# A change to a kernel

A Trainium2 kernel in Tile. Each change is traced through the code before it is run; then its result is given, and at the end why.

## The inputs

From the reference program:

~~~python
D_MODEL = 1024
BATCH = 1
SEQ = 4096
DEPTH = 1
N_MIXERS = 4
N_MEM = 256
MIX_WIDTH = D_MODEL
XATTN_HEADS = 4
XATTN_HEAD_DIM = 64
XATTN_WIDTH = XATTN_HEADS * XATTN_HEAD_DIM
TOK_WIDTH = MIX_WIDTH - XATTN_WIDTH
GMLP_CHUNK = 128
GMLP_HEAD_DIM = 128
GMLP_HEADS = TOK_WIDTH // GMLP_HEAD_DIM
HGRN_HEAD_DIM = 128
HGRN_HEADS = TOK_WIDTH // HGRN_HEAD_DIM
HGRN_CHUNK = 16
POOL_WINDOWS = (2, 4, 8, 16)
POOL_GROUP = TOK_WIDTH // len(POOL_WINDOWS)
LRU_HEAD_DIM = 128
LRU_HEADS = TOK_WIDTH // LRU_HEAD_DIM
CONV_WIDTH = 4
LRU_C = 8.0
ALPHA = (2 * DEPTH) ** 0.25
BETA = (8 * DEPTH) ** -0.25
LN_EPS = 1e-5
RMS_EPS = 1e-6
IN_WIDTH_A = 2 * TOK_WIDTH + XATTN_WIDTH + MIX_WIDTH
IN_WIDTH_B = 3 * TOK_WIDTH + XATTN_WIDTH + MIX_WIDTH
IN_WIDTH_C = TOK_WIDTH + XATTN_WIDTH + MIX_WIDTH
IN_WIDTH_D = TOK_WIDTH + XATTN_WIDTH + MIX_WIDTH
kernel_name = 'hybrid_gmlp_hgrn2_pool_rglru_trunk'
_drawn_inputs = setup_inputs
def setup_inputs(seed: int = 0) -> dict:
    key = jax.random.key(seed)
    ks = jax.random.split(key, 24)
    f32 = jnp.float32
    def nrm(k, shape, scale):
        return jax.random.normal(k, shape, f32) * scale
    nA, nB, nC, nD = n_of_kind(0), n_of_kind(1), n_of_kind(2), n_of_kind(3)
    u = jax.random.uniform(ks[22], (nD, TOK_WIDTH), f32, minval=0.9, maxval=0.999)
    s = u ** (1.0 / LRU_C)
    return {
        'x': nrm(ks[0], (BATCH, SEQ, D_MODEL), 1.0),
        'mem': nrm(ks[1], (BATCH, N_MEM, D_MODEL), 1.0),
        'mem_kv_w': nrm(ks[2], (D_MODEL, 2 * XATTN_WIDTH), D_MODEL ** -0.5),
        'ln_g': 1.0 + nrm(ks[3], (DEPTH, D_MODEL), 0.02),
        'ln_b': nrm(ks[4], (DEPTH, D_MODEL), 0.02),
        'w_out': nrm(ks[5], (DEPTH, MIX_WIDTH, D_MODEL), BETA * MIX_WIDTH ** -0.5),
        'hgrn_lb_logits': 1.0 + nrm(ks[6], (DEPTH, TOK_WIDTH), 0.1),
        'a_w_in': nrm(ks[7], (nA, D_MODEL, IN_WIDTH_A), D_MODEL ** -0.5),
        'a_w_s': nrm(ks[8], (nA, GMLP_HEADS, GMLP_CHUNK, GMLP_CHUNK), GMLP_CHUNK ** -0.5),
        'a_b_s': 1.0 + nrm(ks[9], (nA, GMLP_HEADS, GMLP_CHUNK), 0.02),
        'b_w_in': nrm(ks[10], (nB, D_MODEL, IN_WIDTH_B), D_MODEL ** -0.5),
        'b_norm_g': 1.0 + nrm(ks[11], (nB, TOK_WIDTH), 0.02),
        'c_w_in': nrm(ks[12], (nC, D_MODEL, IN_WIDTH_C), D_MODEL ** -0.5),
        'c_w_pool': nrm(ks[13], (nC, len(POOL_WINDOWS), POOL_GROUP, POOL_GROUP), POOL_GROUP ** -0.5),
        'c_scale': 1.0 + nrm(ks[14], (nC, TOK_WIDTH), 0.02),
        'd_w_in': nrm(ks[15], (nD, D_MODEL, IN_WIDTH_D), D_MODEL ** -0.5),
        'd_conv_w': nrm(ks[16], (nD, CONV_WIDTH, TOK_WIDTH), CONV_WIDTH ** -0.5),
        'd_conv_b': nrm(ks[17], (nD, TOK_WIDTH), 0.02),
        'd_w_gx': nrm(ks[18], (nD, LRU_HEADS, LRU_HEAD_DIM, LRU_HEAD_DIM), LRU_HEAD_DIM ** -0.5),
        'd_b_gx': nrm(ks[19], (nD, LRU_HEADS, LRU_HEAD_DIM), 0.02),
        'd_w_ga': nrm(ks[20], (nD, LRU_HEADS, LRU_HEAD_DIM, LRU_HEAD_DIM), LRU_HEAD_DIM ** -0.5),
        'd_b_ga': nrm(ks[21], (nD, LRU_HEADS, LRU_HEAD_DIM), 0.02),
        'd_a_param': jnp.log(s) - jnp.log1p(-s),
    }
def setup_inputs(seed=0):
    import zlib
    import numpy as np
    out = dict(_drawn_inputs(seed))
    spreads = {}
    factors = {'mem': 3.781, 'mem_kv_w': 3.664, 'ln_g': 3.0, 'ln_b': 2.876, 'a_b_s': 8.0}
    for name, (base, spread) in spreads.items():
        noise = np.random.default_rng([zlib.crc32(name.encode()), seed]).standard_normal(out[name].shape)
        drawn = base * np.exp(spread * noise) if base else spread * noise
        out[name] = __import__('jax').numpy.asarray(drawn.astype(out[name].dtype))
    for name, factor in factors.items():
        out[name] = (out[name] * factor).astype(out[name].dtype)
    return out
~~~

## The kernel

This version passes the check below.

~~~python
from contextlib import ExitStack
import concourse.bass as bass
import concourse.tile as tile
from concourse import mybir
from concourse._compat import with_exitstack
F32 = mybir.dt.float32
F32R = mybir.dt.float32r
AF = mybir.ActivationFunctionType
ALU = mybir.AluOpType
AX = mybir.AxisListType
P = 128
T = 4096
D = 1024
KD = D // P
KH = KD // 2
TOK = 768
XW = 256
NH = 6
HEADS = 4
HD = 64
M = 256
TB = 256
NB = T // TB
EPS = 1e-5
ALPHA = 2.0 ** 0.25
SCALE = HD ** -0.5
WIDTH = (512, 512, 384, 512)
SLICE0 = (0, 4, 8, 11)
SLOT = 4096
@with_exitstack
def trunk_kernel(ctx, tc, xT, x, memT, w_kv, wl, wsT, bsT, ln_g, ln_b, out):
    nc = tc.nc
    const = ctx.enter_context(tc.tile_pool(name="const", bufs=1))
    ringp = ctx.enter_context(tc.tile_pool(name="ringp", bufs=9))
    stagep = ctx.enter_context(tc.tile_pool(name="stagep", bufs=3))
    dram = ctx.enter_context(tc.tile_pool(name="dram", bufs=1, space=bass.MemoryType.DRAM))
    def f(ap):
        return ap.bitcast(F32)
    arena = const.tile([P, 8 * SLOT], F32R, name="arena")
    mhalf = const.tile([P, NH], F32, name="mhalf")
    nc.vector.memset(mhalf, -0.5)
    def ring():
        return ringp.tile([P, 2, KH, P], F32R, name="xc", tag="xc")
    def raw_tile():
        return stagep.tile([P, KH, 2 * P], F32, name="raw", tag="raw", bufs=3)
    def sum_tile():
        return stagep.tile([P, KH, P], F32, name="sums", tag="sums", bufs=3)
    def cs_tile():
        return stagep.tile([P, 512], F32, name="cs", tag="cs", bufs=6)
    def split(hi, lo, src):
        nc.scalar.copy(hi, src)
        nc.vector.tensor_tensor(lo, src, f(hi), op=ALU.subtract)
    def x_parts(r0, r1):
        a11, a21 = r0[:, :, :P], r0[:, :, P:]
        a12, a22 = r1[:, :, :P], r1[:, :, P:]
        s1, s2, s3, s4 = (sum_tile() for _ in range(4))
        tt = nc.gpsimd.tensor_tensor
        yield a11
        tt(s1, a21, a22, op=ALU.add)
        tt(s2, s1, a11, op=ALU.subtract)
        yield s2
        yield s1
        yield a12
        tt(s3, a11, a21, op=ALU.subtract)
        yield s3
        tt(s4, a12, s2, op=ALU.subtract)
        yield s4
        yield a22
    def w_parts(r0, r1):
        b11, b12 = r0[:, :, :P], r0[:, :, P:]
        b21, b22 = r1[:, :, :P], r1[:, :, P:]
        t1, t2, t3, t4 = (sum_tile() for _ in range(4))
        tt = nc.gpsimd.tensor_tensor
        yield b11
        tt(t1, b12, b11, op=ALU.subtract)
        tt(t2, b22, t1, op=ALU.subtract)
        yield t2
        yield t1
        yield b21
        tt(t3, b22, b12, op=ALU.subtract)
        yield t3
        yield b22
        tt(t4, b21, t2, op=ALU.subtract)
        yield t4
    def load_pair(src0, src1):
        r0, r1 = raw_tile(), raw_tile()
        nc.sync.dma_start(r0, src0)
        nc.sync.dma_start(r1, src1)
        return r0, r1
    def parts_of(src, make):
        tiles = []
        for part in make(*load_pair(src[:, :KH, :], src[:, KH:, :])):
            t = ring()
            split(t[:, 0], t[:, 1], part)
            tiles.append(t)
        return tiles
    def view(off, n):
        return arena[:, off:off + 2 * KH * n].rearrange("p (h k n) -> p h k n", h=2, k=KH)
    w_d = [None] + [[dram.tile([P, 2, KH, WIDTH[g]], F32, name=f"wd{g}_{i}") for i in range(7)]
                    for g in range(1, 4)]
    places = [
        [i * SLOT for i in range(7)],
        [7 * SLOT] + [i * SLOT for i in range(6)],
        [6 * SLOT, 6 * SLOT + 3072] + [i * 3072 for i in range(5)],
        [28672 - 4096, 28672, 0, 4096, 8192, 12288 + 4096, 12288 + 8192],
    ]
    places[3] = [24576 - 1024, 28672 - 1024, 0, 4096, 8192, 12288, 16384]
    def first_weights():
        for j in range(WIDTH[0] // P):
            js = slice(j * P, (j + 1) * P)
            for i, part in enumerate(w_parts(*load_pair(wl[SLICE0[0] + j, 0], wl[SLICE0[0] + j, 1]))):
                w = view(places[0][i], WIDTH[0])
                split(w[:, 0, :, js], w[:, 1, :, js], part)
    def prepare_slice(n):
        g = max(i for i in range(4) if SLICE0[i] <= n)
        j = n - SLICE0[g]
        js = slice(j * P, (j + 1) * P)
        for i, part in enumerate(w_parts(*load_pair(wl[n, 0], wl[n, 1]))):
            t = ring()
            split(t[:, 0], t[:, 1], part)
            nc.sync.dma_start(w_d[g][i][:, :, :, js], f(t))
    def weights(g, load=True):
        ws = [view(o, WIDTH[g]) for o in places[g]]
        if load:
            for w, d in zip(ws, w_d[g]):
                nc.sync.dma_start(f(w), d)
        return ws
    def product(acc, t, w, first):
        for k in range(KH):
            for i, (a, b) in enumerate(((0, 0), (0, 1), (1, 0))):
                nc.tensor.matmul(acc, t[:, a, k, :], w[:, b, k, :], start=first and k == 0 and i == 0,
                                 stop=k == KH - 1 and i == 2, skip_group_check=True)
    def gemm(psum, xs, ws, n, done):
        def acc(name):
            return psum.tile([P, 512], F32, name=name, tag="acc")[:, :n]
        def cs():
            return cs_tile()[:, :n]
        ax = acc("accx")
        product(ax, xs[0], ws[0], True)
        s1 = cs()
        nc.scalar.copy(s1, ax)
        aw = acc("accw")
        product(aw, xs[1], ws[1], True)
        u2 = cs()
        nc.vector.tensor_tensor(u2, aw, s1, op=ALU.add)
        aq = acc("accq")
        product(aq, xs[2], ws[2], True)
        s5 = cs()
        nc.scalar.copy(s5, aq)
        nc.gpsimd.tensor_tensor(s5, s5, s1, op=ALU.add)
        product(ax, xs[3], ws[3], False)
        done(0, 0, ax)
        product(aw, xs[4], ws[4], False)
        nc.vector.tensor_tensor(s5, aw, s5, op=ALU.add)
        done(1, 1, s5)
        product(aq, xs[5], ws[5], False)
        nc.vector.tensor_tensor(u2, aq, u2, op=ALU.add)
        done(0, 1, u2)
        product(aw, xs[6], ws[6], False)
        nc.vector.tensor_tensor(s1, aw, s1, op=ALU.add)
        done(1, 0, s1)
    def transposed(dst, src, c):
        nc.vector.transpose(dst[:, :, c, :], src)
    z1_d = [dram.tile([P, 2, TOK], F32, name=f"z1d{b}") for b in range(NB)]
    q_d = [dram.tile([HEADS, P, TB], F32, name=f"qd{b}") for b in range(NB)]
    gx_d = [dram.tile([2, P, TB], F32, name=f"gxd{b}") for b in range(NB)]
    z_d = [dram.tile([KD, P, TB], F32, name=f"zd{b}") for b in range(NB)]
    x_d = [[dram.tile([P, 2, KH, P], F32, name=f"xd{b}_{i}") for i in range(7)] for b in range(NB)]
    p_d = [dram.tile([2 * HEADS, P, TB], F32, name=f"pd{i}") for i in range(2)]
    def scatter(dst, src):
        dv = dst.rearrange("k (j i) (q s) -> q i (k j) s", j=4, q=4)
        for q in range(4):
            nc.sync.dma_start(dv[q], src[q * 32:(q + 1) * 32].rearrange("i j c t -> i j (c t)"))
    for g in range(2):
        with tc.tile_pool(name=f"mix{g}", bufs=1) as pool, \
                tc.tile_pool(name=f"acc{g}", bufs=6, space=bass.MemoryType.PSUM) as psum, \
                tc.tile_pool(name=f"oth{g}", bufs=2, space=bass.MemoryType.PSUM) as psum2:
            bs = pool.tile([P, NH], F32, name="bs")
            wm = pool.tile([P, 2, 3, P], F32R, name="wm")
            if g == 0:
                first_weights()
            nxt = parts_of(xT[0], x_parts)
            ws = weights(g, load=g > 0)
            nc.sync.dma_start(bs, bsT)
            wraw = pool.tile([P, 3, P], F32, name="wraw", tag="vg")
            nc.sync.dma_start(wraw, wsT[:, 3 * g:3 * g + 3, :])
            nc.gpsimd.affine_select(out=wraw, in_=wraw, pattern=[[0, 3], [1, P]], compare_op=ALU.is_ge,
                                    fill=0.0, base=0, channel_multiplier=-1)
            split(wm[:, 0], wm[:, 1], wraw)
            for b in range(NB):
                xs = nxt
                if g == 1:
                    for i, t in enumerate(xs):
                        nc.sync.dma_start(x_d[b][i], f(t))
                if b + 1 < NB:
                    nxt = parts_of(xT[b + 1], x_parts)
                if g == 0 and b % 2 == 1 and b // 2 < 7:
                    prepare_slice(SLICE0[1] + b // 2)
                elif g == 1 and b % 4 == 1:
                    prepare_slice(SLICE0[3] + b // 4)
                vg = pool.tile([P, 3, 2, P], F32, name="vg", tag="vg")
                u = pool.tile([P, 2, 3 * P], F32, name="u", bufs=2)
                if g == 0:
                    qq = pool.tile([P, 2, HEADS, 2, HD], F32, name="qq")
                    qt = pool.tile([P, 16, 2, 32], F32, name="qt")
                else:
                    gt = pool.tile([P, 8, 2, 32], F32, name="gt")
                def done(i, j, ap):
                    if j == 0:
                        nc.scalar.activation(vg[:, :, i, :], ap[:, :3 * P].rearrange("p (g c) -> p g c", g=3),
                                             AF.Gelu_apprx_tanh)
                    else:
                        nc.scalar.activation(u[:, i, :], ap[:, :3 * P], AF.Gelu_apprx_tanh)
                    rest = ap[:, 3 * P:]
                    if g == 0:
                        rest = rest.rearrange("p (h d) -> p h d", h=2)
                        hi, lo = (qq[:, i, 2 * j:2 * j + 2, a, :] for a in range(2))
                        nc.scalar.copy(hi.bitcast(F32R), rest)
                        nc.vector.tensor_tensor(lo.bitcast(F32R), rest, hi, op=ALU.subtract)
                    else:
                        transposed(gt[:, 4 * j:4 * j + 4], rest, i)
                gemm(psum, xs, ws, 512, done)
                if g == 0:
                    for c in range(2):
                        transposed(qt, qq[:, c].rearrange("p h a d -> p (h a d)"), c)
                    dv = q_d[b].rearrange("h (j i) (c q t) -> c q i (h j) t", j=4, c=2, q=4)
                    for c in range(2):
                        for q in range(4):
                            nc.sync.dma_start(dv[c, q], qt[q * 32:(q + 1) * 32, :, c, :])
                else:
                    scatter(gx_d[b], gt)
                st = pool.tile([P, 3, 2, 6], F32, name="st", bufs=2)
                mv = pool.tile([P, 3, 2, 2], F32, name="mv", bufs=2)
                rs = pool.tile([P, 3, 2], F32, name="rs", bufs=2)
                nm = pool.tile([P, 3, 2], F32, name="nm", bufs=2)
                for c in range(2):
                    for h in range(3):
                        nc.vector.bn_stats(st[:, h, c, :], vg[:, h, c, :])
                for c in range(2):
                    for h in range(3):
                        nc.vector.bn_aggr(mv[:, h, c, :], st[:, h, c, :])
                nc.vector.tensor_scalar(rs, mv[:, :, :, 1], EPS, None, op0=ALU.add)
                nc.gpsimd.tensor_tensor(rs, rs, mhalf.rearrange("p (h c) -> p h c", c=2), op=ALU.pow)
                nc.vector.scalar_tensor_tensor(nm, mv[:, :, :, 0], -1.0, rs, op0=ALU.mult, op1=ALU.mult)
                for c in range(2):
                    for h in range(3):
                        nc.scalar.activation(vg[:, h, c, :], vg[:, h, c, :], AF.Identity,
                                             bias=nm[:, h, c:c + 1], scale=rs[:, h, c:c + 1])
                vn = pool.tile([P, 2, 3, 2, P], F32R, name="vn")
                split(vn[:, 0], vn[:, 1], vg)
                for h in range(3):
                    ps = psum2.tile([P, 2, P], F32, name="mixed", tag="oth")
                    for i, (a, v) in enumerate(((0, 0), (0, 1), (1, 0))):
                        nc.tensor.matmul(ps, wm[:, a, h, :], vn[:, v, h, :, :], start=i == 0, stop=i == 2)
                    hs = slice(h * P, (h + 1) * P)
                    nc.vector.scalar_tensor_tensor(u[:, :, hs], ps, bs[:, 3 * g + h:3 * g + h + 1], u[:, :, hs],
                                                   op0=ALU.add, op1=ALU.mult)
                nc.sync.dma_start(z1_d[b][:, :, 3 * g * P:3 * (g + 1) * P], u)
    with tc.tile_pool(name="att", bufs=1) as pool, \
            tc.tile_pool(name="acc2", bufs=5, space=bass.MemoryType.PSUM) as psum, \
            tc.tile_pool(name="oth2", bufs=3, space=bass.MemoryType.PSUM) as psum2:
        base = 5 * 3072
        def region(n):
            nonlocal base
            base += n
            return arena[:, base - n:base]
        kst = region(2048).rearrange("p (a h m) -> p a h m", a=2, h=HEADS)
        vst = region(1024).rearrange("p (a h d) -> p a h d", a=2, h=HEADS)
        pT = region(4096).rearrange("p (a j t) -> p a j t", a=2, j=2 * HEADS)
        qss = [region(1024).rearrange("p (h t) -> p h t", h=HEADS) for _ in range(2)]
        def oth(name):
            return psum2.tile([P, 2, TB], F32, name=name, tag="oth")
        def load_x(b):
            tiles = []
            for d in x_d[b]:
                t = ring()
                nc.sync.dma_start(f(t), d)
                tiles.append(t)
            return tiles
        def memory():
            pk, pv = oth("pk"), oth("pv")
            for h in range(4):
                mr, w0 = raw_tile(), raw_tile()
                mrv = mr[:, :2, :]
                nc.sync.dma_start(mrv, memT[:, 2 * h:2 * h + 2, :])
                wv = w0.rearrange("p (k a) c -> p k (a c)", k=2)
                nc.sync.dma_start(wv, w_kv.rearrange("(k p) c -> p k c", p=P)[:, 2 * h:2 * h + 2, :])
                mt = ring().rearrange("p h k c -> p h (k c)").rearrange("p h (k m) -> p h k m", k=2)
                split(mt[:, 0], mt[:, 1], mrv)
                for kk in range(2):
                    k = 2 * h + kk
                    wt = ring().rearrange("p h k c -> p h (k c)")
                    split(wt[:, 0], wt[:, 1], wv[:, kk, :])
                    for j in range(2):
                        for i, (a, b) in enumerate(((0, 0), (0, 1), (1, 0))):
                            nc.tensor.matmul(pk[:, j, :], wt[:, a, j * P:(j + 1) * P], mt[:, b, kk, :],
                                             start=k == 0 and i == 0 and j == 0, stop=k == KD - 1 and i == 2,
                                             skip_group_check=True)
                    for j in range(2):
                        for i, (a, b) in enumerate(((0, 0), (0, 1), (1, 0))):
                            nc.tensor.matmul(pv[:, j, :], mt[:, a, kk, j * P:(j + 1) * P], wt[:, b, 2 * P:],
                                             start=k == 0 and i == 0 and j == 0, stop=k == KD - 1 and i == 2,
                                             skip_group_check=True)
            for h in range(HEADS):
                hp, j = divmod(h, 2)
                s = slice(j * HD, (j + 1) * HD)
                o = slice((1 - j) * HD, (2 - j) * HD)
                split(kst[s, 0, h], kst[s, 1, h], pk[s, hp, :])
                nc.vector.tensor_copy(kst[o, 0, h], f(kst[s, 0, h]))
                nc.vector.tensor_copy(kst[o, 1, h], f(kst[s, 1, h]))
            for mh in range(2):
                for h in range(HEADS):
                    e = h % 2
                    split(vst[:, mh, h, e * HD:(e + 1) * HD], vst[:, mh, h, (1 - e) * HD:(2 - e) * HD],
                          pv[:, mh, h * HD:(h + 1) * HD])
        def scores(b):
            qs = qss[b % 2]
            nc.sync.dma_start(f(qs), q_d[b].rearrange("h p t -> p h t"))
            pts = [raw_tile().rearrange("p k c -> p (k c)").rearrange("p (j c t) -> p j c t", j=16, c=2)
                   for _ in range(2)]
            for c in range(2):
                for hp in range(2):
                    ps = oth("sc")
                    for e in range(2):
                        for i in range(2):
                            nc.tensor.matmul(ps[:, e, :], qs[:, 2 * hp + e, c * P:(c + 1) * P], kst[:, i, 2 * hp + e, :],
                                             start=i == 0, stop=i == 1)
                    nm = pool.tile([P, 2], F32, name="nm", bufs=2)
                    sm = pool.tile([P, 2], F32, name="sm", bufs=2)
                    nc.vector.tensor_reduce(nm, ps, axis=AX.X, op=ALU.max)
                    nc.vector.tensor_scalar(nm, nm, -SCALE, None, op0=ALU.mult)
                    p = sum_tile().rearrange("p k c -> p (k c)").rearrange("p (h m) -> p h m", h=2)
                    for e in range(2):
                        nc.scalar.activation(p[:, e, :], ps[:, e, :], AF.Exp, bias=nm[:, e:e + 1], scale=SCALE,
                                             accum_out=sm[:, e:e + 1])
                    nc.vector.reciprocal(sm, sm)
                    nc.gpsimd.tensor_tensor(p, p, sm.unsqueeze(2).broadcast_to([P, 2, M]), op=ALU.mult)
                    transposed(pts[hp], p.rearrange("p h m -> p (h m)"), c)
            for hp in range(2):
                scatter(p_d[b % 2][4 * hp:4 * hp + 4], pts[hp])
        def weights_of(b):
            nc.sync.dma_start(f(pT[:, 1]), p_d[b % 2].rearrange("k p t -> p k t"))
            split(pT[:, 0], pT[:, 1], f(pT[:, 1]))
        def attend(b, gx):
            zx = pool.tile([P, 2, TB], F32, name="zx")
            for hp in range(2):
                ps = oth("at")
                for e in range(2):
                    h = 2 * hp + e
                    for i, (mh, a) in enumerate(((0, 0), (0, 1), (1, 0), (1, 1))):
                        nc.tensor.matmul(ps[:, e, :], vst[:, mh, h, :], pT[:, a, 2 * h + mh, :],
                                         start=i == 0, stop=i == 3)
                for e in range(2):
                    s = slice(e * HD, (e + 1) * HD)
                    o = slice((1 - e) * HD, (2 - e) * HD)
                    nc.scalar.copy(zx[s, hp, :], ps[o, e, :])
                    nc.vector.tensor_tensor(zx[s, hp, :], ps[s, e, :], zx[s, hp, :], op=ALU.add)
            nc.vector.tensor_tensor(zx, zx, gx, op=ALU.mult)
            nc.sync.dma_start(z_d[b][NH:].rearrange("k p t -> p k t"), zx)
        memory()
        ws = weights(2)
        nxt = load_x(0)
        scores(0)
        weights_of(0)
        for b in range(NB):
            xs = nxt
            if b + 1 < NB:
                nxt = load_x(b + 1)
            z1 = pool.tile([P, 2, TOK], F32, name="z1", bufs=2)
            nc.sync.dma_start(z1, z1_d[b])
            gx = pool.tile([P, 2, TB], F32, name="gx", bufs=2)
            nc.sync.dma_start(gx, gx_d[b].rearrange("k p t -> p k t"))
            nc.scalar.activation(gx, gx, AF.Silu)
            zt = pool.tile([P, 24, 2, 32], F32, name="zt")
            def done(i, j, ap):
                gate = ap
                if (i, j) == (0, 0):
                    gate = cs_tile()[:, :384]
                nc.scalar.activation(gate, ap, AF.Silu)
                z = z1[:, i, j * 384:(j + 1) * 384]
                nc.gpsimd.tensor_tensor(z, z, gate, op=ALU.mult)
                transposed(zt[:, 12 * j:12 * j + 12], z, i)
            gemm(psum, xs, ws, 384, done)
            scatter(z_d[b][:NH], zt)
            attend(b, gx)
            if b + 1 < NB:
                scores(b + 1)
                weights_of(b + 1)
    with tc.tile_pool(name="fin", bufs=1) as pool, \
            tc.tile_pool(name="acc3", bufs=8, space=bass.MemoryType.PSUM) as psum:
        ws = weights(3)
        nxt = parts_of(z_d[0].rearrange("k p t -> p k t"), x_parts)
        lg = pool.tile([P, D], F32, name="lg")
        lb = pool.tile([P, D], F32, name="lb")
        nc.sync.dma_start(lg, ln_g.partition_broadcast(P))
        nc.sync.dma_start(lb, ln_b.partition_broadcast(P))
        H = D // 2
        for b in range(NB):
            xs = nxt
            if b + 1 < NB:
                nxt = parts_of(z_d[b + 1].rearrange("k p t -> p k t"), x_parts)
            xr = []
            for i in range(2):
                t = pool.tile([P, D], F32, name="xr", bufs=4)
                for a in range(4):
                    r0 = b * TB + (a % 2) * P + (2 * i + a // 2) * 32
                    nc.sync.dma_start(t[a * 32:(a + 1) * 32, :], x[r0:r0 + 32, :])
                nc.scalar.mul(t, t, ALPHA)
                xr.append(t)
            def cs():
                return cs_tile()
            def acc(name):
                return psum.tile([P, 512], F32, name=name, tag="acc")
            st = pool.tile([P, 2, 2, 6], F32, name="st", bufs=2)
            mv = pool.tile([P, 2, 2], F32, name="mv", bufs=2)
            rs = pool.tile([P, 2], F32, name="rs", bufs=2)
            def done(i, j, ap, base):
                r = xr[i][:, j * H:(j + 1) * H]
                nc.vector.tensor_tensor(r, ap, base, op=ALU.add)
                nc.vector.bn_stats(st[:, i, j, :], r)
            def finish(i):
                r = xr[i]
                nc.vector.bn_aggr(mv[:, i, :], st[:, i])
                nc.vector.tensor_scalar(rs[:, i:i + 1], mv[:, i, 1:2], EPS, None, op0=ALU.add)
                nc.gpsimd.tensor_tensor(rs[:, i:i + 1], rs[:, i:i + 1], mhalf[:, :1], op=ALU.pow)
                nc.vector.scalar_tensor_tensor(r, r, mv[:, i, 0:1], lg, op0=ALU.subtract, op1=ALU.mult)
                nc.vector.scalar_tensor_tensor(r, r, rs[:, i:i + 1], lb, op0=ALU.mult, op1=ALU.add)
                for a in range(4):
                    r0 = b * TB + (a % 2) * P + (2 * i + a // 2) * 32
                    nc.sync.dma_start(out[r0:r0 + 32, :], r[a * 32:(a + 1) * 32, :])
            add = nc.gpsimd.tensor_tensor
            ax = acc("accx")
            product(ax, xs[0], ws[0], True)
            s1 = cs()
            nc.scalar.copy(s1, ax)
            b12, b22 = cs(), cs()
            add(b12, s1, xr[0][:, H:], op=ALU.add)
            aw = acc("accw")
            product(aw, xs[1], ws[1], True)
            nc.vector.tensor_tensor(b12, aw, b12, op=ALU.add)
            aq = acc("accq")
            product(aq, xs[2], ws[2], True)
            nc.scalar.copy(b22, aq)
            add(b22, b22, s1, op=ALU.add)
            add(b22, b22, xr[1][:, H:], op=ALU.add)
            add(s1, s1, xr[1][:, :H], op=ALU.add)
            product(ax, xs[3], ws[3], False)
            done(0, 0, ax, xr[0][:, :H])
            product(aw, xs[4], ws[4], False)
            done(1, 1, aw, b22)
            product(aq, xs[5], ws[5], False)
            done(0, 1, aq, b12)
            finish(0)
            product(aw, xs[6], ws[6], False)
            done(1, 0, aw, s1)
            finish(1)
def kernel(**inputs):
    import numpy as np
    import concourse.bacc as bacc
    from concourse.bass_utils import run_bass_kernel_spmd
    x = np.ascontiguousarray(inputs["x"]).reshape(T, D)
    w_in = np.asarray(inputs["a_w_in"])[0]
    w_out = np.asarray(inputs["w_out"])[0]
    u, v, q, g = np.split(w_in, [TOK, 2 * TOK, 2 * TOK + XW], axis=1)
    gx = g[:, TOK:]
    halves = [
        (np.concatenate([v[:, :384], q[:, :P]], 1), np.concatenate([u[:, :384], q[:, P:]], 1)),
        (np.concatenate([v[:, 384:], gx[:, :P]], 1), np.concatenate([u[:, 384:], gx[:, P:]], 1)),
        (g[:, :384], g[:, 384:TOK]),
        (w_out[:, :512], w_out[:, 512:]),
    ]
    slices = []
    for n0, n1 in halves:
        for j in range(n0.shape[1] // P):
            s = np.concatenate([n0[:, j * P:(j + 1) * P], n1[:, j * P:(j + 1) * P]], 1)
            slices.append(s.reshape(2, KH, P, 2 * P).transpose(0, 2, 1, 3))
    arrays = {
        "xT": np.ascontiguousarray(x.reshape(NB, TB, KD, P).transpose(0, 3, 2, 1)),
        "x": x,
        "memT": np.ascontiguousarray(np.asarray(inputs["mem"]).reshape(M, KD, P).transpose(2, 1, 0)),
        "w_kv": np.ascontiguousarray(inputs["mem_kv_w"]),
        "wl": np.ascontiguousarray(np.stack(slices)),
        "wsT": np.ascontiguousarray(np.asarray(inputs["a_w_s"])[0].transpose(2, 0, 1)),
        "bsT": np.ascontiguousarray(np.asarray(inputs["a_b_s"])[0].T),
        "ln_g": np.ascontiguousarray(np.asarray(inputs["ln_g"])[0]),
        "ln_b": np.ascontiguousarray(np.asarray(inputs["ln_b"])[0]),
    }
    nc = bacc.Bacc("TRN2", target_bir_lowering=False, num_devices=1, dynamic_dma_scratch_size=1024)
    args = [nc.dram_tensor(n, a.shape, F32, kind="ExternalInput").ap() for n, a in arrays.items()]
    o = nc.dram_tensor("out", (T, D), F32, kind="ExternalOutput").ap()
    with tile.TileContext(nc, schedule_with_timeline_sim=True) as tc:
        trunk_kernel(tc, *args, o)
    res = run_bass_kernel_spmd(nc, [arrays], core_ids=[0])
    return np.asarray(res.results[0]["out"]).reshape(1, T, D)
~~~

## The check

Each version is built for the chip and then run in the instruction-level simulator with its race detector on. The run must end, and the outputs must be finite and agree with the reference within bounds. A version can fail by a data race, a semaphore race, a deadlock, NaN or inf, wrong values, a read of memory that it has not written, or a refusal by the build. The simulator fills memory that was never written with NaN and refuses most reads of bytes that still belong to an earlier tile. Tile gives a tile its slot at its first write; tiles of one tag take their slots in the order in which the code first writes them, while other ready work may be reordered; a deadlock over slots is found when the kernel is built.

## Change 1, to the kernel above

~~~diff
--- before.py
+++ after.py
@@ -55,14 +55,14 @@
         a12, a22 = r1[:, :, :P], r1[:, :, P:]
         s1, s2, s3, s4 = (sum_tile() for _ in range(4))
         tt = nc.gpsimd.tensor_tensor
-        yield a11
         tt(s1, a21, a22, op=ALU.add)
         tt(s2, s1, a11, op=ALU.subtract)
         yield s2
+        yield a11
         yield s1
-        yield a12
         tt(s3, a11, a21, op=ALU.subtract)
         yield s3
+        yield a12
         tt(s4, a12, s2, op=ALU.subtract)
         yield s4
         yield a22
@@ -71,14 +71,14 @@
         b21, b22 = r1[:, :, :P], r1[:, :, P:]
         t1, t2, t3, t4 = (sum_tile() for _ in range(4))
         tt = nc.gpsimd.tensor_tensor
-        yield b11
         tt(t1, b12, b11, op=ALU.subtract)
         tt(t2, b22, t1, op=ALU.subtract)
         yield t2
+        yield b11
         yield t1
-        yield b21
         tt(t3, b22, b12, op=ALU.subtract)
         yield t3
+        yield b21
         yield b22
         tt(t4, b21, t2, op=ALU.subtract)
         yield t4
@@ -135,12 +135,12 @@
             return psum.tile([P, 512], F32, name=name, tag="acc")[:, :n]
         def cs():
             return cs_tile()[:, :n]
+        aw = acc("accw")
+        product(aw, xs[0], ws[0], True)
         ax = acc("accx")
-        product(ax, xs[0], ws[0], True)
+        product(ax, xs[1], ws[1], True)
         s1 = cs()
         nc.scalar.copy(s1, ax)
-        aw = acc("accw")
-        product(aw, xs[1], ws[1], True)
         u2 = cs()
         nc.vector.tensor_tensor(u2, aw, s1, op=ALU.add)
         aq = acc("accq")
@@ -148,11 +148,11 @@
         s5 = cs()
         nc.scalar.copy(s5, aq)
         nc.gpsimd.tensor_tensor(s5, s5, s1, op=ALU.add)
-        product(ax, xs[3], ws[3], False)
-        done(0, 0, ax)
-        product(aw, xs[4], ws[4], False)
+        product(aw, xs[3], ws[3], False)
         nc.vector.tensor_tensor(s5, aw, s5, op=ALU.add)
         done(1, 1, s5)
+        product(ax, xs[4], ws[4], False)
+        done(0, 0, ax)
         product(aq, xs[5], ws[5], False)
         nc.vector.tensor_tensor(u2, aq, u2, op=ALU.add)
         done(0, 1, u2)
@@ -171,6 +171,49 @@
         dv = dst.rearrange("k (j i) (q s) -> q i (k j) s", j=4, q=4)
         for q in range(4):
             nc.sync.dma_start(dv[q], src[q * 32:(q + 1) * 32].rearrange("i j c t -> i j (c t)"))
+    k_d = [dram.tile([P, HEADS, M], F32, name=f"kd{i}") for i in range(2)]
+    v_d = dram.tile([P, 2, HEADS, P], F32, name="vd")
+    def memory(psum):
+        pk, pv = (psum.tile([P, 2, TB], F32, name=n, tag="acc") for n in ("pk", "pv"))
+        for h in range(4):
+            mr, w0 = raw_tile(), raw_tile()
+            mrv = mr[:, :2, :]
+            nc.sync.dma_start(mrv, memT[:, 2 * h:2 * h + 2, :])
+            wv = w0.rearrange("p (k a) c -> p k (a c)", k=2)
+            nc.sync.dma_start(wv, w_kv.rearrange("(k p) c -> p k c", p=P)[:, 2 * h:2 * h + 2, :])
+            mt = ring().rearrange("p h k c -> p h (k c)").rearrange("p h (k m) -> p h k m", k=2)
+            split(mt[:, 0], mt[:, 1], mrv)
+            for kk in range(2):
+                k = 2 * h + kk
+                wt = ring().rearrange("p h k c -> p h (k c)")
+                split(wt[:, 0], wt[:, 1], wv[:, kk, :])
+                for j in range(2):
+                    for i, (a, b) in enumerate(((0, 0), (0, 1), (1, 0))):
+                        nc.tensor.matmul(pk[:, j, :], wt[:, a, j * P:(j + 1) * P], mt[:, b, kk, :],
+                                         start=k == 0 and i == 0 and j == 0, stop=k == KD - 1 and i == 2,
+                                         skip_group_check=True)
+                for j in range(2):
+                    for i, (a, b) in enumerate(((0, 0), (0, 1), (1, 0))):
+                        nc.tensor.matmul(pv[:, j, :], mt[:, a, kk, j * P:(j + 1) * P], wt[:, b, 2 * P:],
+                                         start=k == 0 and i == 0 and j == 0, stop=k == KD - 1 and i == 2,
+                                         skip_group_check=True)
+        kst = [ring().rearrange("p a k c -> p (a k c)").rearrange("p (h m) -> p h m", h=HEADS) for _ in range(2)]
+        vst = ring().rearrange("p a k c -> p (a k c)").rearrange("p (a h d) -> p a h d", a=2, h=HEADS)
+        for h in range(HEADS):
+            hp, j = divmod(h, 2)
+            s = slice(j * HD, (j + 1) * HD)
+            o = slice((1 - j) * HD, (2 - j) * HD)
+            split(kst[0][s, h], kst[1][s, h], pk[s, hp, :])
+            for t in kst:
+                nc.vector.tensor_copy(t[o, h], f(t[s, h]))
+        for mh in range(2):
+            for h in range(HEADS):
+                e = h % 2
+                split(vst[:, mh, h, e * HD:(e + 1) * HD], vst[:, mh, h, (1 - e) * HD:(2 - e) * HD],
+                      pv[:, mh, h * HD:(h + 1) * HD])
+        for t, d in zip(kst, k_d):
+            nc.sync.dma_start(d, f(t))
+        nc.sync.dma_start(v_d, f(vst))
     for g in range(2):
         with tc.tile_pool(name=f"mix{g}", bufs=1) as pool, \
                 tc.tile_pool(name=f"acc{g}", bufs=6, space=bass.MemoryType.PSUM) as psum, \
@@ -198,6 +241,8 @@
                     prepare_slice(SLICE0[1] + b // 2)
                 elif g == 1 and b % 4 == 1:
                     prepare_slice(SLICE0[3] + b // 4)
+                if g == 1 and b == 3:
+                    memory(psum)
                 vg = pool.tile([P, 3, 2, P], F32, name="vg", tag="vg")
                 u = pool.tile([P, 2, 3 * P], F32, name="u", bufs=2)
                 if g == 0:
@@ -277,42 +322,6 @@
                 nc.sync.dma_start(f(t), d)
                 tiles.append(t)
             return tiles
-        def memory():
-            pk, pv = oth("pk"), oth("pv")
-            for h in range(4):
-                mr, w0 = raw_tile(), raw_tile()
-                mrv = mr[:, :2, :]
-                nc.sync.dma_start(mrv, memT[:, 2 * h:2 * h + 2, :])
-                wv = w0.rearrange("p (k a) c -> p k (a c)", k=2)
-                nc.sync.dma_start(wv, w_kv.rearrange("(k p) c -> p k c", p=P)[:, 2 * h:2 * h + 2, :])
-                mt = ring().rearrange("p h k c -> p h (k c)").rearrange("p h (k m) -> p h k m", k=2)
-                split(mt[:, 0], mt[:, 1], mrv)
-                for kk in range(2):
-                    k = 2 * h + kk
-                    wt = ring().rearrange("p h k c -> p h (k c)")
-                    split(wt[:, 0], wt[:, 1], wv[:, kk, :])
-                    for j in range(2):
-                        for i, (a, b) in enumerate(((0, 0), (0, 1), (1, 0))):
-                            nc.tensor.matmul(pk[:, j, :], wt[:, a, j * P:(j + 1) * P], mt[:, b, kk, :],
-                                             start=k == 0 and i == 0 and j == 0, stop=k == KD - 1 and i == 2,
-                                             skip_group_check=True)
-                    for j in range(2):
-                        for i, (a, b) in enumerate(((0, 0), (0, 1), (1, 0))):
-                            nc.tensor.matmul(pv[:, j, :], mt[:, a, kk, j * P:(j + 1) * P], wt[:, b, 2 * P:],
-                                             start=k == 0 and i == 0 and j == 0, stop=k == KD - 1 and i == 2,
-                                             skip_group_check=True)
-            for h in range(HEADS):
-                hp, j = divmod(h, 2)
-                s = slice(j * HD, (j + 1) * HD)
-                o = slice((1 - j) * HD, (2 - j) * HD)
-                split(kst[s, 0, h], kst[s, 1, h], pk[s, hp, :])
-                nc.vector.tensor_copy(kst[o, 0, h], f(kst[s, 0, h]))
-                nc.vector.tensor_copy(kst[o, 1, h], f(kst[s, 1, h]))
-            for mh in range(2):
-                for h in range(HEADS):
-                    e = h % 2
-                    split(vst[:, mh, h, e * HD:(e + 1) * HD], vst[:, mh, h, (1 - e) * HD:(2 - e) * HD],
-                          pv[:, mh, h * HD:(h + 1) * HD])
         def scores(b):
             qs = qss[b % 2]
             nc.sync.dma_start(f(qs), q_d[b].rearrange("h p t -> p h t"))
@@ -341,7 +350,10 @@
         def weights_of(b):
             nc.sync.dma_start(f(pT[:, 1]), p_d[b % 2].rearrange("k p t -> p k t"))
             split(pT[:, 0], pT[:, 1], f(pT[:, 1]))
-        def attend(b, gx):
+        def attend(b):
+            gx = pool.tile([P, 2, TB], F32, name="gx", bufs=2)
+            nc.sync.dma_start(gx, gx_d[b].rearrange("k p t -> p k t"))
+            nc.scalar.activation(gx, gx, AF.Silu)
             zx = pool.tile([P, 2, TB], F32, name="zx")
             for hp in range(2):
                 ps = oth("at")
@@ -357,20 +369,27 @@
                     nc.vector.tensor_tensor(zx[s, hp, :], ps[s, e, :], zx[s, hp, :], op=ALU.add)
             nc.vector.tensor_tensor(zx, zx, gx, op=ALU.mult)
             nc.sync.dma_start(z_d[b][NH:].rearrange("k p t -> p k t"), zx)
-        memory()
+        def load_z(b):
+            z1 = pool.tile([P, 2, TOK], F32, name="z1", bufs=2)
+            nc.sync.dma_start(z1, z1_d[b])
+            return z1
         ws = weights(2)
-        nxt = load_x(0)
+        nxt = load_x(0), load_z(0)
+        for i in range(2):
+            nc.sync.dma_start(f(kst[:, i]), k_d[i])
+        nc.sync.dma_start(f(vst), v_d)
         scores(0)
         weights_of(0)
+        scores(1)
         for b in range(NB):
-            xs = nxt
+            xs, z1 = nxt
             if b + 1 < NB:
-                nxt = load_x(b + 1)
-            z1 = pool.tile([P, 2, TOK], F32, name="z1", bufs=2)
-            nc.sync.dma_start(z1, z1_d[b])
-            gx = pool.tile([P, 2, TB], F32, name="gx", bufs=2)
-            nc.sync.dma_start(gx, gx_d[b].rearrange("k p t -> p k t"))
-            nc.scalar.activation(gx, gx, AF.Silu)
+                nxt = load_x(b + 1), load_z(b + 1)
+            attend(b)
+            if b + 1 < NB:
+                weights_of(b + 1)
+            if b + 2 < NB:
+                scores(b + 2)
             zt = pool.tile([P, 24, 2, 32], F32, name="zt")
             def done(i, j, ap):
                 gate = ap
@@ -382,10 +401,6 @@
                 transposed(zt[:, 12 * j:12 * j + 12], z, i)
             gemm(psum, xs, ws, 384, done)
             scatter(z_d[b][:NH], zt)
-            attend(b, gx)
-            if b + 1 < NB:
-                scores(b + 1)
-                weights_of(b + 1)
     with tc.tile_pool(name="fin", bufs=1) as pool, \
             tc.tile_pool(name="acc3", bufs=8, space=bass.MemoryType.PSUM) as psum:
         ws = weights(3)
@@ -429,14 +444,14 @@
                     r0 = b * TB + (a % 2) * P + (2 * i + a // 2) * 32
                     nc.sync.dma_start(out[r0:r0 + 32, :], r[a * 32:(a + 1) * 32, :])
             add = nc.gpsimd.tensor_tensor
+            aw = acc("accw")
+            product(aw, xs[0], ws[0], True)
             ax = acc("accx")
-            product(ax, xs[0], ws[0], True)
+            product(ax, xs[1], ws[1], True)
             s1 = cs()
             nc.scalar.copy(s1, ax)
             b12, b22 = cs(), cs()
             add(b12, s1, xr[0][:, H:], op=ALU.add)
-            aw = acc("accw")
-            product(aw, xs[1], ws[1], True)
             nc.vector.tensor_tensor(b12, aw, b12, op=ALU.add)
             aq = acc("accq")
             product(aq, xs[2], ws[2], True)
@@ -444,10 +459,10 @@
             add(b22, b22, s1, op=ALU.add)
             add(b22, b22, xr[1][:, H:], op=ALU.add)
             add(s1, s1, xr[1][:, :H], op=ALU.add)
-            product(ax, xs[3], ws[3], False)
+            product(aw, xs[3], ws[3], False)
+            done(1, 1, aw, b22)
+            product(ax, xs[4], ws[4], False)
             done(0, 0, ax, xr[0][:, :H])
-            product(aw, xs[4], ws[4], False)
-            done(1, 1, aw, b22)
             product(aq, xs[5], ws[5], False)
             done(0, 1, aq, b12)
             finish(0)
~~~

### Trace

1. The hunks, in order.
- `x_parts` and `w_parts`: yields reordered; touches `sums` (3 slots) and the meaning of `xs[i]`, `ws[i]`, `x_d[b][i]`, `w_d[g][i]`.
- `gemm`, two hunks: `aw` now opens first; products 3 and 4 swap accumulators; tags `acc`, `cs`.
- New `k_d`, `v_d` in DRAM; `memory(psum)` moved, with `pk`, `pv` on tag `acc` and `kst`, `vst` as `xc` ring tiles.
- `if g == 1 and b == 3: memory(psum)` placed between the prefetch and `gemm`.
- Old `memory()` removed.
- `attend(b)` loads `gx` itself.
- Phase 2 loop: `load_z`, loads of `kst` and `vst` from DRAM, `scores` two blocks ahead (`qss`, `p_d`, `pT`, `raw`).
- Final phase: the same product reorder as in `gemm`.

2. Do the parts still pair? The x order is s2, a11, s1, s3, a12, s4, a22. The w order is t2, b11, t1, t3, b21, b22, t4. The pairs are (s2,t2), (a11,b11), (s1,t1), (s3,t3), (a12,b21), (s4,b22), (a22,t4), the same seven as before.
- `aw` takes s2·t2 (index 0), s3·t3 (index 3), a22·t4 (index 6).
- `ax` takes a11·b11 (index 1), copied to `s1`, then a12·b21 (index 4).
- `u2 = aw + s1` is issued before `product(aw, xs[3], ...)`, so it reads s2·t2 alone.
- `done(1, 0, s1)` uses `aw` after all three products.

Each accumulator is its own [P, 512] fp32 tile, one bank, so `start=True` on `ax` clears no bit of `aw`. The final phase has the same pairing, and `finish(0)` still follows `done(0, 0)` and `done(0, 1)`. The sums are unchanged.

3. Does `sums` with 3 slots block under the new order? s1, s2, s3 take three slots. s4 needs s1 released; s1 is last read by `tt(s2, s1, a11)` and by its split into ring tile index 2. s4 feeds index 5, later than index 2. With t1 to t4 the pattern is the same, so no cycle arises here.

4. Ring count in an ordinary trip. `ringp` has `bufs=9`, one tag `xc`. At trip b, `xs` is 7 tiles written during trip b-1. They are read by the spill to `x_d` and by `gemm(b)`. The order of first writes is: `xs`(b) ×7, `nxt`(b+1) ×7, any `prepare_slice` ×7, then the next trip's parts.
- Two of `nxt` fit at once. The other five wait for `gemm(b)` to release `xs[0..4]`, and the scheduler may run that work early because it is other ready work.
- `nxt` stays live until `gemm(b+1)`, which leaves 9 − 7 = 2 slots.
- Each `prepare_slice` tile is freed by its own `dma_start(w_d...)`, so one slot is enough.
- In the last trip, b = 15, there is no `nxt` and nothing waits.

5. Trip g = 1, b = 3. Here `3 % 4 == 3`, so there is no `prepare_slice`. The order on `xc` is `nxt`(4) ×7, then memory's tiles: for each h, `mt`, `wt`, `wt`; then `kst[0]`, `kst[1]`, `vst`.
- Memory's first ring write, `split(mt[:, 0], mt[:, 1], mrv)`, comes after all 7 tiles of `nxt`(4) have slots.
- That needs at least 5 of `xs`(3) released: 7 + 7 − 9 = 5.
- `xs`(3) are released only by the products of `gemm(3)`.
- So memory's first matmul depends on `gemm(3)` having progressed.

6. Can `gemm(3)` progress first? Its accumulators come from `psum.tile(..., name=name, tag="acc")`. The new line `psum.tile([P, 2, TB], F32, name=n, tag="acc")` puts `pk` and `pv` on the same tag of the same pool. [P, 2, 256] fp32 is 2048 bytes, one bank, so the size fits, and 2 + 3 tiles fit in 6 slots. The order is the problem. Tiles of one tag are first written in code order, and the code writes `pk`, then `pv`, before `gemm(3)` writes `accw`. The chain is:
- `accw`(3)'s first write follows the first write of `pv`.
- The first writes of `pk` and `pv` are matmuls that read `mt` and `wt`, which are ring tiles.
- `mt` follows `nxt`(4)[6] in ring order.
- `nxt`(4)[2] already needs a tenth slot: 7 of `xs`(3) plus `nxt`[0] and `nxt`[1] fill all 9.
- A slot frees only when `product(aw, xs[0], ws[0], True)` of `gemm(3)` has read `xs[0]`, and that product is the first write of `accw`(3).

The chain closes on itself. The spill `dma_start(x_d[b][i], f(t))` frees nothing, because the matmul readers remain. In the passing code `memory()` ran before `load_x(0)` with the ring empty and `pk`, `pv` on tag `oth`; moving it removed both protections.

7. A second count, which ignores the `acc` order. Suppose `gemm(3)` finishes and frees all of `xs`(3). `nxt`(4) holds 7 slots until `gemm(4)`, and 2 are free.
- `mt` plus one `wt` use exactly 2, which fits.
- `kst[0]` and `kst[1]` are both written in the h = 0 split and stay live until `dma_start(d, f(t))`, so they take both slots.
- `vst` waits for one of them. The `k_d` stores read only `kst`, so they can go first and free a slot.

This tail fits narrowly and adds no fault; the cycle in step 6 stands alone.

8. Who writes the moved data? `kst[0][s, h]` and `kst[1][s, h]` come from the split, and the `o` half from the copies. `vst` is covered for both mh, all four h and both halves. Each ring tile is 2·4·128 = 1024 elements, which equals 4·256 for `k_d[i]` and 2·4·128 for `v_d`. The split reads PSUM on ScalarE and VectorE, with one PSUM input each. The arena regions run from 15360 to 24576; the g = 2 weights lie at 0–15360 and 24576–30720, so there is no overlap.

9. The phase 2 pipeline.
- The prologue runs `scores(0)`, `weights_of(0)`, `scores(1)`.
- Trip 0 runs `attend(0)` reading `pT`, then `weights_of(1)` from `p_d[1]`, then `scores(2)` into `p_d[0]`, which `weights_of(0)` has already read.
- Trip 7 runs `weights_of(8)` from `p_d[0]`, then `scores(9)` into `p_d[1]`.
- Trip 14 runs `weights_of(15)` and skips `scores`; trip 15 only attends.
- `qss[b % 2]` alternates the same way.
- `z1` with `bufs=2` holds b and b+1, and `z1`(b+2) waits for `gemm(b)`'s `done` calls, which come earlier in code.
- In the ring, `load_x(b+1)` waits on `gemm(b)`. That `gemm` uses `acc2` and `cs`, while `attend` and `scores` use `oth`, `raw` and `sums` and take no ring tile, so step 6's cycle does not recur here.

10. Weighing. The arithmetic reorder, the DRAM staging and the phase 2 pipeline close. The one fault found is the cycle at g = 1, b = 3: `xc` is full with 7 + 2 tiles, `mt` is queued behind `nxt`(4), `pk` and `pv` need `mt`, and `accw`(3) is queued behind them on `acc`. Both links are first-write orders within a tag, so the cycle holds on every schedule. The forecast is a deadlock over slots, found when the kernel is built.

Verdict before the run: it deadlocks (chance of passing: 12 in 100).

### Result

The version deadlocked.

~~~text
DeadlockException: Deadlock detected!
Tile xc_4583 (needed by I-4584, InstTensorCopy from kernel.py::51) is waiting for a slot of tag 'xc' (without tag= or offset=, a tile's tag is its name) of pool 'ringp' (bufs=9); all of that tag's slots are held by xc_4381, xc_4384, xc_4387, xc_4391, xc_4394, xc_4398, xc_4401, xc_4577, xc_4580.
Tile sums_4574 (needed by I-4593, InstTensorTensor from kernel.py::66) is waiting for a slot of tag 'sums' (without tag= or offset=, a tile's tag is its name) of pool 'stagep' (bufs=3); all of that tag's slots are held by sums_4571, sums_4572, sums_4573.
Tile raw_4639 (needed by I-4641, InstDMACopy from kernel.py::181) is waiting for a slot of tag 'raw' (without tag= or offset=, a tile's tag is its name) of pool 'stagep' (bufs=3); all of that tag's slots are held by raw_4568, raw_4602, raw_4603.
If the tiles on a line above must be live at the same time, raise bufs= for their tag or give some of them another tag.
  line 506, in kernel: with tile.TileContext(nc, schedule_with_timeline_sim=True) as tc:
~~~

## Trying a fix

Steps 5 and 6 found this: `xc` is held by seven `xs`(3) tiles, `xc_4381` to `xc_4401`, and two prefetched ones, `xc_4577` and `xc_4580`; `xc_4583` waits. `sums_4574` and `raw_4639` queue behind. `memory(psum)` must precede the prefetch.

~~~diff
--- before.py
+++ after.py
@@ -236,4 +236,6 @@
                     for i, t in enumerate(xs):
                         nc.sync.dma_start(x_d[b][i], f(t))
+                if g == 1 and b == 3:
+                    memory(psum)
                 if b + 1 < NB:
                     nxt = parts_of(xT[b + 1], x_parts)
@@ -242,6 +244,4 @@
                 elif g == 1 and b % 4 == 1:
                     prepare_slice(SLICE0[3] + b // 4)
-                if g == 1 and b == 3:
-                    memory(psum)
                 vg = pool.tile([P, 3, 2, P], F32, name="vg", tag="vg")
                 u = pool.tile([P, 2, 3 * P], F32, name="u", bufs=2)
~~~

With seven `xs`(3) slots held, `mt` and one `wt` fit in the other two, and `pk` and `pv` no longer wait for `gemm(3)`. The prefetch then follows in the ordinary pattern. The narrow point is the tail: `kst[0]` and `kst[1]` fill both slots, and a `k_d` store, later in code but independent, can free one for `vst`. The two-block-ahead scores have not been reached by a run yet. A pass is likely. Chance of passing: 82 in 100.

The patched version passed the check.

The run confirms that the build finishes and the check passes, the narrow `kst` and `vst` tail included; the patched version was not run on a chip. The patch cures the fault. It gives up ring slots for the prefetch while `memory(psum)` fills them. "`memory(psum)` must precede the prefetch" is too strong: by the code, a call after `gemm` would also break the `acc` link. The reorders and pipeline passed only together, so none is proven alone.

## Why change 1 failed

The rule is the check's: tiles of one tag are first written in code order. A block that takes ring tiles after a prefetch therefore waits until all of the prefetch's tiles have slots. `pk` and `pv` are first written by matmuls that read those waiting ring tiles, and, standing before `gemm` on `acc`, they hold back the products that free the ring. The message shows the full ring; the `acc` link comes from the code. Before the change, `memory()` ran with no prefetched parts live and with `pk` and `pv` on `oth`.

On a chip. The build stops while the instructions are being ordered, so no program exists and nothing reaches a chip.

The trace in hindsight. Step 6 decided it, with the right cause, and step 5 supplied the ring order. The passing run agrees with that cause: the patched version keeps `pk` and `pv` on `acc` ahead of `accw`(3), and takes `mt` out from behind the prefetch. Step 7 counted the tail with `nxt`(4) as the seven holders; in the patched version `xs`(3) are the seven, the count is the same, and it fits. The reorder of step 2, the staging of step 8 and the pipeline of step 9 stand in the patched version, which supports them together and for the simulator only. The trace did not follow `raw`.

To carry over. When a block is moved between a prefetch and the code that frees the prefetch's slots, list every tag it uses. If it queues behind the prefetch on one full tag and ahead of the freeing code on another, and its first write on the second tag needs the tile that waits on the first, the first-write orders form a cycle.
